# A change to a kernel

A Trainium2 kernel in raw Bass. Each change is traced through the code before it is run; then its result is given, and at the end why.

## The inputs

From the reference program:

~~~python
D_MODEL = 1024
BATCH = 1
SEQ = 512
DEPTH = 1
CHUNK = 64
Q_BLOCK = 128
CONV_DIM = D_MODEL // 2
CONV_WIDTH = 3
N_HEADS = 8
NOPE_DIM = 64
ROPE_DIM = 32
V_DIM = 64
Q_LORA = 384
KV_LORA = 256
ROPE_THETA = 10000.0
D_FF = 2816
PLE_DIM = 256
EPS = 1e-6
QK_DIM = NOPE_DIM + ROPE_DIM
SPLIT_SIZES = (CONV_DIM, CONV_DIM, CONV_DIM, Q_LORA, KV_LORA, ROPE_DIM, D_MODEL, D_MODEL)
N_IN = CONV_DIM * 3 + Q_LORA + KV_LORA + ROPE_DIM + 2 * D_MODEL
DEPTH_2 = 2
N_A_LAYERS = DEPTH_2 // 2
N_B_LAYERS = DEPTH_2 - N_A_LAYERS
MEM_LEN = 256
MEM_HEADS = 4
MEM_HEAD_DIM = 64
MEM_W = MEM_HEADS * MEM_HEAD_DIM
MIX_W = D_MODEL
MAIN_W = MIX_W - MEM_W
GLA_HEADS = 4
GLA_DV = MAIN_W // GLA_HEADS
GLA_DK = GLA_DV // 2
GLA_RANK = 16
GLA_GATE_NORM = 16.0
GLA_CHUNK = 16
NSA_HEADS = 12
NSA_GROUPS = 4
NSA_HEAD_DIM = MAIN_W // NSA_HEADS
NSA_REP = NSA_HEADS // NSA_GROUPS
CMP_BLOCK = 32
CMP_STRIDE = 16
CMP_HIDDEN = 128
SEL_BLOCK = 64
SEL_TOPK = 16
WINDOW = 512
Q_BLOCK_2 = 64
def setup_inputs(seed=0):
    out = dict(first_inputs(seed))
    for name, value in second_inputs(seed + 1).items():
        if name != "x":
            out[name + "_2"] = value
    return out
def setup_inputs(seed=0):
    import zlib
    import numpy as np
    out = dict(_drawn_inputs(seed))
    spreads = {}
    factors = {'g_q_lat': 8.0,
     'g_kv_lat': 7.558,
     'b_ffn_conv': 7.341,
     'mem_2': 2.972,
     'norm_mix_2': 8.0,
     'norm_mem_2': 8.0,
     'w_mem_kv_2': 2.954,
     'norm_ffn_2': 8.0,
     'conv_b_2': 8.0,
     'gla_w_gate_up_2': 4.158,
     'gla_b_gate_2': 37.217,
     'gla_out_norm_2': 8.0,
     'kv_norm_2': 24.841,
     'cmp_pos_2': 32.265,
     'cmp_b1_2': 176.815,
     'cmp_b2_2': 200.0,
     'rel_bias_2': 12.988,
     'final_norm_2': 22.89}
    for name, (base, spread) in spreads.items():
        noise = np.random.default_rng([zlib.crc32(name.encode()), seed]).standard_normal(out[name].shape)
        drawn = base * np.exp(spread * noise) if base else spread * noise
        out[name] = jnp.asarray(drawn.astype(out[name].dtype))
    for name, factor in factors.items():
        out[name] = (out[name] * factor).astype(out[name].dtype)
    return out
~~~

## The kernel

This version passes the check below. Parts that the changes do not touch are left out, as marked.

~~~python
from contextlib import ExitStack
import numpy as np
import concourse.bass as bass
from concourse import mybir
P = 128
S = 512
TT = S // P
D = 1024
KD = D // P
EPS = 1e-6
NEG = -1e30
CONV = 512
KC_ = CONV // P
# ... lines 14 to 18 left out
F_DIM = 2816
KF_ = F_DIM // P
# ... lines 21 to 31 left out
RING = 4
RAW = 2
UNIT = 1024
# ... lines 35 to 40 left out
WIDE = 3
# ... lines 42 to 53 left out
    units, at = [], UNIT
# ... lines 55 to 61 left out
def _cols(w, first, n=P):
    out = []
    for k in range(-(-w.shape[0] // P)):
        b = np.zeros((P, P), np.float32)
        rows = w[k * P:(k + 1) * P, first:first + n]
# ... lines 67 to 71 left out
def weight_units(a):
    u = []
    def tiles(w, firsts, n=P):
        u.extend(_pack([b for f in firsts for b in _cols(w, f, n)]))
    def spread(cols_, order=range(KD)):
        u.extend(_pack([c[k] for k in order for c in cols_[:WIDE]] + sum(cols_[WIDE:], [])))
# ... lines 78 to 93 left out
    at = 3 * CONV
# ... lines 95 to 152 left out
    at, where = 0, {}
# ... lines 154 to 170 left out
        at = COL[name] + shift
# ... lines 172 to 194 left out
        at = COL[f"pos{i}"]
        out[:, at:at + LP] = a["cmp_pos_2"][i].reshape(LP, P).T
        at = COL[f"w2_{i}"]
# ... lines 198 to 213 left out
def rows(a):
# ... lines 215 to 240 left out
    sums, masks = [(t > i) | (i == P - 1)], [np.eye(P)]
# ... lines 242 to 272 left out
    def did(self, ins, sem, wait=True):
# ... lines 274 to 280 left out
    def at(self, sem):
        n = self.n.get(sem, 0)
        if self.loop is None:
            return n
        i, start, per = self.loop
        return i * per[sem] + n if sem in per else n
# ... lines 287 to 289 left out
        _, start, per = self.loop
        for sem, n in self.n.items():
# ... lines 292 to 295 left out
def build_program(nc, weights, x_t, p_t, mem_t, cols, rws, positions, rel, wgate, consts, chunk, buckets,
# ... lines 297 to 304 left out
    whi = fix("whi", [P, RING, UNIT], F32R)
    wlo = fix("wlo", [P, RING, UNIT], F32R)
    h = fix("h", [P, KD, S])
    x_at = base[0]
    xhi = fix("xhi", [P, KD, S], F32R)
    xlo = fix("xlo", [P, KD, S], F32R)
    col = fix("col", [P, N_COL])
    row = fix("row", [P, N_ROW])
# ... lines 313 to 332 left out
    def put(name, shape, at, dt=F32):
# ... lines 334 to 337 left out
    fhi = put("fhi", [P, KF_, S], 0, F32R)
    flo = put("flo", [P, KF_, S], 44 * KB, F32R)
# ... lines 340 to 361 left out
    y_d = nc.alloc_sbuf_tensor_at("y_d", [P, KD, S], F32, offset=x_at + 16 * KB)
# ... lines 363 to 412 left out
    acc = ctx.enter_context(nc.psum_tensor("acc", [P, 4, S], F32))
# ... lines 414 to 437 left out
    sem = {n: ctx.enter_context(nc.semaphore(n)) for n in names}
    loaded = [ctx.enter_context(nc.semaphore(f"w_loaded{j}")) for j in range(RING)]
    in_x = [ctx.enter_context(nc.semaphore(f"in_x{j}")) for j in range(4)]
    mark = {}
# ... lines 442 to 477 left out
    class Plan:
# ... lines 479 to 503 left out
        def bank(self, item):
            return (item + self.shift) % 4
# ... lines 506 to 517 left out
        before, (a0, a1) = c["latest"], place(c, k)
# ... lines 519 to 523 left out
        before, x = c["held"], c["items"][e][j]
# ... lines 525 to 533 left out
    def _(sp):
# ... lines 535 to 544 left out
        for j in range(RAW, RING):
            sp.wait_ge(sem["w_split"], j - RAW + 1)
            load(j, j)
        with sp.Fori(1, N_UNITS // RING) as i:
            for j in range(RING):
                sp.wait_ge(sem["w_split"], i * RING + (j - RAW + 1))
                load(i * RING + j, j)
        for unit in range(N_UNITS // RING * RING, N_UNITS):
            sp.wait_ge(sem["w_split"], unit - RAW + 1)
# ... lines 554 to 559 left out
    def _(pool):
        def split(unit, j, turn, used):
            pool.wait_ge(loaded[j], turn)
            if used is not None:
                pool.wait_ge(sem["w_used"], used)
            pool.sem_inc(sem["w_open"], 1)
            nc.gpsimd.tensor_scalar(whi[:, j, :], wraw[:, j % RAW, :], 1.0, 1.0, ALU.mult, ALU.mult).then_inc(sem["w_hi"], 1)
            pool.wait_ge(sem["w_hi"], unit + 1)
            nc.gpsimd.tensor_tensor(wlo[:, j, :], wraw[:, j % RAW, :], plain(whi[:, j, :]),
                                    ALU.subtract).then_inc(sem["w_split"], 1)
        def split_part(j, part, hi, lo, at):
            nc.gpsimd.tensor_scalar(whi[:, j, part], wraw[:, j, part], 1.0, 1.0, ALU.mult, ALU.mult).then_inc(sem[hi], 1)
# ... lines 572 to 598 left out
        def add_squares(made, first, last):
            for k in range(first, last):
# ... lines 601 to 604 left out
                else:
                    pool.wait_ge(sem["ss_added"], made + k)
                    ins = nc.gpsimd.tensor_tensor(sqsum[:, :], sqsum[:, :], of, ALU.add)
                ins.then_inc(sem["ss_added"], 1)
        def normalise(plan, s):
            for c, j in [(c, j) for c in plan.couples for j in range(TT)]:
                pool.wait_ge(sem["r_ready"], (c["item"] + 2 * j) // 2 + 1)
                for e in range(2):
                    x = c["items"][e][j]
                    p_ = s[:, 2 * c["slot"] + e, x["off"]:x["off"] + x["n"]]
                    r = stat[:, c["slot"], 2, 2 * j + e:2 * j + e + 1]
# ... lines 616 to 623 left out
        splits(RAW, U_LATENT + RING - 1)
        normalise(plan_a, s_a)
        splits(U_LATENT + RING - 1, U_UP0 + WIDE)
        add_squares(SQ_UP0, 0, KD // 2)
        splits(U_UP0 + WIDE, U_UP0 + WIDE + 1)
        add_squares(SQ_UP0, KD // 2, KD)
        splits(U_UP0 + WIDE + 1, U_GLA + WIDE)
        add_squares(SQ_GLA, 0, KD // 2)
        splits(U_GLA + WIDE, U_GLA + WIDE + 1)
        add_squares(SQ_GLA, KD // 2, KD)
        splits(U_GLA + WIDE + 1, U_MEMORY + RING - 1)
# ... lines 635 to 639 left out
        for pair in range(2):
# ... lines 641 to 643 left out
            nc.gpsimd.tensor_tensor(xlo[:, 6 + pair, :], mo[:, pair, :], plain(xhi[:, 6 + pair, :]), ALU.subtract)\
                .then_inc(sem["mo_ready"], 1)
        splits(U_MEMORY + RING - 1, U_BRANCH - 2)
# ... lines 647 to 659 left out
    def _(pe):
        t = 0
        un = 0
        xs = 0
# ... lines 664 to 666 left out
        def bank(tile, n=S, p=P):
            return acc[0:p, tile % 4, 0:n]
# ... lines 669 to 672 left out
        def again(count):
            pe.wait_ge(sem["acc_free"], t - 2)
            for _ in range(count):
                nc.tensor.matmul(bank(t - 3), fhi[:, 0, 0:P], fhi[:, 1, :], start=True, stop=True)
        def open_tile(tile, turn=None):
            if turn is not None:
                pe.wait_ge(sem["acc_free"], turn)
            elif tile >= 4:
                pe.wait_ge(sem["acc_free"], tile - 3)
        def three(o, a_hi, a_lo, b_hi, b_lo, start, stop, begins=False, done=None):
            m = nc.tensor.matmul(o, a_hi, b_hi, start=start, stop=False)
            if begins:
                m.then_inc(sem["w_used"], 1)
            nc.tensor.matmul(o, a_lo, b_hi, start=False, stop=False)
            m = nc.tensor.matmul(o, a_hi, b_lo, start=False, stop=stop)
            if done is not None:
                m.then_inc(done, 1)
        def spread(x_hi, x_lo, arrivals=None, between=None, order=range(KD), begun=(), apart=0, early=None):
            nonlocal t, un
            if arrivals is None:
                arrivals = {k: xs + k + 1 for k in range(KD)}
            for turn, k in enumerate(order):
                if between and k in between:
                    between[k]()
                if k in arrivals:
                    pe.wait_ge(sem["x_ready"], arrivals[k])
                for m in range(WIDE):
                    if (turn, m) in begun:
                        continue
                    if turn == 0 and m >= apart:
                        open_tile(t + m - apart)
                    piece = turn * WIDE + m
                    if early and piece in early:
                        pe.wait_ge(sem["w_first"], early[piece])
                    elif piece % 8 == 0 or (early and piece in (2 * WIDE, 12)):
                        pe.wait_ge(sem["w_split"], un + 1)
                    slot, c = un % RING, piece % 8 * P
                    three(sc[:, m, :] if m < apart else bank(t + m - apart), whi[:, slot, c:c + P], wlo[:, slot, c:c + P], x_hi[:, k, :],
                          x_lo[:, k, :], turn == 0, turn == KD - 1, piece % 8 == 0 and un > 0,
                          (sem["apart_ready"] if m < apart else sem["acc_ready"]) if turn == KD - 1 else None)
                    un += piece % 8 == 7
            t += WIDE - apart
        def stationary(x_hi, x_lo, kts, tiles, n=S, fresh=0, late=None, between=None, release=False):
            nonlocal t, un
            piece = 0
            for m in range(tiles):
                open_tile(t)
                for k in range(kts):
                    if piece % 8 == 0:
                        pe.wait_ge(sem["w_split"], un + 1)
                    if m == 0 and k < fresh and (late is None or k == 0 or k > late):
                        pe.wait_ge(sem["x_ready"], xs + (k if late is None else max(k, late)) + 1)
                    if between and (m, k) in between:
                        between[m, k]()
                    slot, c = un % RING, piece % 8 * P
                    three(bank(t, n), whi[:, slot, c:c + P], wlo[:, slot, c:c + P], x_hi[:, k, 0:n],
                          x_lo[:, k, 0:n], k == 0, k == kts - 1, piece % 8 == 0 and un > 0,
                          sem["acc_ready"] if k == kts - 1 else
                          sem["x_free"] if release and m == tiles - 1 else None)
                    piece += 1
                    if piece % 8 == 0 or (m == tiles - 1 and k == kts - 1):
# ... lines 734 to 736 left out
        def hidden(j):
            nonlocal t
            open_tile(t)
            for k in range(LP):
                m = nc.tensor.matmul(bank(t, NG * NCMP), w1[:, 2 * j + k // 8, k % 8 * P:(k % 8 + 1) * P], zw[j][:, k, :],
                                     start=k == 0, stop=k == LP - 1)
            m.then_inc(sem["acc_ready"], 1)
            t += 1
        def led(x_hi, x_lo, kts, tiles):
            nonlocal t, un
            order = [(m, k) for k in range(kts) for m in range(WIDE)] + [(m, k) for m in range(WIDE, tiles) for k in range(kts)]
            for piece, (m, k) in enumerate(order):
                if k == 0:
                    open_tile(t + m)
                if m == 0:
                    pe.wait_ge(sem["x_ready"], xs + k + 1)
                if piece % 8 == 0:
                    pe.wait_ge(sem["w_split"], un + 1)
                slot, c = un % RING, piece % 8 * P
                three(bank(t + m), whi[:, slot, c:c + P], wlo[:, slot, c:c + P], x_hi[:, k, :], x_lo[:, k, :],
# ... lines 757 to 762 stand in the diff
            assert groups % 4 == 0
            with pe.Fori(0, turns) as i:
                for m in range(groups):
                    open_tile(t + m, i * groups + (t + m - 3))
                    for k in range(kts):
                        unit = m * per + k // 8
                        if k % 8 == 0:
                            pe.wait_ge(sem["w_split"], i * (groups * per) + (un + unit + 1))
                        if fresh and m == 0 and k in fresh:
                            pe.wait_ge(sem["x_ready"], fresh[k])
                        slot, c = (un + unit) % RING, k % 8 * P
                        three(bank(t + m), whi[:, slot, c:c + P], wlo[:, slot, c:c + P], x_hi[:, k, :],
                              x_lo[:, k, :], k == 0, k == kts - 1, k % 8 == 0,
                              sem["acc_ready"] if k == kts - 1 else None)
            t += turns * groups
            un += turns * groups * per
        def moving(x_hi, x_lo, kts, n, tiles=TT, release=False):
            nonlocal t, un
            per = UNIT // n
            for k in range(kts):
                if k % per == 0:
                    pe.wait_ge(sem["w_split"], un + 1)
                slot, c = un % RING, k % per * n
                for i in range(tiles):
                    if k == 0:
                        open_tile(t + i)
                    a = slice(i * P, (i + 1) * P)
                    three(bank(t + i, n), x_hi[:, k, a], x_lo[:, k, a], whi[:, slot, c:c + n],
                          wlo[:, slot, c:c + n], k == 0, k == kts - 1, k % per == 0 and i == 0,
                          sem["acc_ready"] if k == kts - 1 else
                          sem["x_free"] if release and i == tiles - 1 else None)
                if k % per == per - 1 or k == kts - 1:
                    un += 1
            t += tiles
        def narrow(o, w, width, done):
            strips = P // width
            for k in range(KD):
                g = k % strips
                m = nc.tensor.matmul(o[g * width:(g + 1) * width, :], w[:, k, :], h[:, k, :], start=k < strips,
                                     stop=k >= KD - strips, skip_group_check=True)
            m.then_inc(done, 1)
        def half_moving(half):
            nonlocal t, un
            for i in range(2):
                open_tile(t + i)
            for k in range(KD):
                if k % 4 == 0:
                    pe.wait_ge(sem["w_split"], un + k // 4 + 1)
                slot, c = (un + k // 4) % RING, k % 4 * 256
                for i in range(2):
                    a = slice((2 * half + i) * P, (2 * half + i + 1) * P)
                    three(bank(t + i, 256), xhi[:, k, a], xlo[:, k, a], whi[:, slot, c:c + 256],
                          wlo[:, slot, c:c + 256], k == 0, k == KD - 1, half and k % 4 == 0 and i == 0,
                          sem["acc_ready"] if k == KD - 1 else None)
            un += 2 * half
            t += 2
        def sum_features(n, tiles=TT, last=None, meanwhile=None):
            nonlocal bc, ss
# ... lines 821 to 828 left out
            for i in range(tiles):
                m = nc.tensor.matmul(pv[:, i:i + 1], sqsum[:, i * P:(i + 1) * P], ones[:, 0:1],
                                     start=last is None or i == 0, stop=last is None, skip_group_check=True)
            if meanwhile is not None:
                meanwhile()
            if last is not None:
                pe.wait_ge(sem["sq_ready"], N_SQUARES)
                for i in range(tiles):
                    m = nc.tensor.matmul(pv[:, i:i + 1], last[:, i * P:(i + 1) * P], ones[:, 0:1],
                                         start=False, stop=True, skip_group_check=True)
            m.then_inc(sem["bc_ready"], 1)
            bc += 1
        def spread_roots(of, tiles=TT, o=pv, done="rs_ready"):
# ... lines 842 to 845 left out
        def memory(layer, sums, roots):
            nonlocal t, un, xs
            _, m_hi, m_lo = mem[layer]
            mark["mem", layer] = t
            for k in range(KD):
                pe.wait_ge(sem["x_ready"], xs + k + 1)
                if k % 2 == 0:
                    pe.wait_ge(sem["w_split"], un + 1)
                if k == sums:
                    sum_features(KD)
                if k == roots:
                    spread_roots(root_t)
                slot, c = un % RING, k % 2 * (UNIT // 2)
                first, last = k == 0, k == KD - 1
                done = sem["acc_ready"] if last else None
                for i in range(2):
                    if first:
                        open_tile(t + i)
                    w = slice(c + i * P, c + (i + 1) * P)
                    three(bank(t + i, MEM), whi[:, slot, w], wlo[:, slot, w], m_hi[:, k, :], m_lo[:, k, :],
                          first, last, k % 2 == 0 and i == 0, done)
                w = slice(c + 2 * P, c + UNIT // 2)
                for i in range(2):
                    if first:
                        open_tile(t + 2 + i)
                    a = slice(i * P, (i + 1) * P)
# ... lines 872 to 876 left out
        def compressed_scores(j):
# ... lines 878 to 886 left out
            m.then_inc(sem["acc_ready"], 1)
            t += 1
        def compressed_turn(j):
# ... lines 890 to 892 left out
            for i in range(TT):
                part = slice(i * P, (i + 1) * P)
                m = nc.tensor.transpose(sc[:, j % 2, part], s_c[:, j, part], ident)
            m.then_inc(sem["ct_ready"], 1)
        def query_part(k):
            nonlocal un
            if k == 0:
                pe.wait_ge(sem["w_split"], un + 1)
                pe.wait_ge(sem["rs_taken"], bc)
                pe.wait_ge(sem["o_free"], pairs_done)
            slot, w = un % RING, slice(k * P, (k + 1) * P)
            three(pv[:, :], whi[:, slot, w], wlo[:, slot, w], xhi[:, k, :], xlo[:, k, :], k == 0, k == KD - 1, k == 0,
                  sem["mq_ready"] if k == KD - 1 else None)
            un += k == KD - 1
        def branch_part(k):
            if k == 0:
                pe.wait_ge(sem["rs_taken"], bc)
            slot, c = (un - 1) % RING, (KC_ + k) * P
            three(pv[:, :], whi[:, slot, c:c + P], wlo[:, slot, c:c + P], yhi[:, k, :], ylo[:, k, :], k == 0, k == KC_ - 1,
                  done=sem["ya_ready"] if k == KC_ - 1 else None)
        def attention(plan, s, pts, between=None, meanwhile=None):
            nonlocal pairs_done
# ... lines 915 to 919 left out
            def scores(n, j):
                c, g = plan.couple(n), n * TT + j
                if between and g in between:
                    between[g]()
                for e in range(2):
                    item = c["item"] + 2 * j + e
                    if item - plan.first["item"] < 4:
                        pe.wait_ge(sem["acc_free"], opened - (opened - 1 - plan.bank(item)) % 4)
                    else:
                        pe.wait_ge(sem["s_ready"], item - 3)
                for e in range(2):
                    x = c["items"][e][j]
                    nc.tensor.matmul(acc[:, plan.bank(c["item"] + 2 * j + e), 0:x["n"]], x["q"][0], x["k"], start=True,
# ... lines 933 to 935 left out
            def turn(c, k):
                for e in range(2):
# ... lines 938 to 946 left out
                    for b, a in enumerate(blocks):
                        m = nc.tensor.transpose(sc[:, e, b * P:(b + 1) * P], s[:, 2 * c["slot"] + e, a:a + P], ident)
                    m.then_inc(sem["t_ready"], 1)
            def values(c, k):
                nonlocal pairs_done
                last = k == len(c["turns"][0]) - 1
# ... lines 953 to 958 left out
                if last and c["compressed"] is not None:
                    pair = c["compressed"]
                    pe.wait_ge(sem["pc_ready"], pair // 2 + 1)
                    nc.tensor.matmul(o, vcw[:, pair, :], pt_c[pair // 2], start=False, stop=False, skip_group_check=True)
                for part in range(len(c["turns"][0][k])):
                    size = P * len(c["turns"][0][k][part]["src"])
                    for e in range(2):
                        m = nc.tensor.matmul(o[e * 64:e * 64 + 64, S - size:S], c["turns"][e][k][part]["v"],
                                             pts[:, e, c0:c0 + size], start=c["opens"] and k == 0,
                                             stop=c["closes"] and last, skip_group_check=True)
                    c0 += size
                m.then_inc(sem["pv_done"], 1)
                pairs_done += last and c["closes"]
# ... lines 972 to 981 left out
                    turn(b, 1)
                    if not c:
                        values(b, 0)
                if c:
                    scores(n, 2)
                    scores(n, 3)
                if third(b):
                    turn(b, 2)
                if c and third(a):
                    values(a, 2)
                if c and b:
                    values(b, 0)
                if b:
                    values(b, 1)
# ... lines 996 to 1002 stand in the diff
            xs += KD
# ... lines 1004 to 1011 stand in the diff
        pe.wait_ge(sem["hi_ready"], 1)
        idle(N_IDLE[1])
        pe.wait_ge(sem["w_first"], 1)
        idle(N_IDLE[2])
        spread(xhi, xlo, early={0: 2, WIDE: 4, 8: 6})
        pe.wait_ge(sem["in_const"], 16)
        xs += KD
        stationary(xhi, xlo, KD, 1, between={(0, 2): lambda: sum_features(KD), (0, 4): lambda: spread_roots(root_t)})
        stationary_loop(xhi, xlo, 2)
        pe.wait_ge(sem["in_rel"], 16)
        pe.wait_ge(sem["in_bk"], 16)
        for n0, n1 in ((0, S), (S, TW)):
            open_tile(t)
            nc.tensor.matmul(bank(t, n1 - n0, NH), relv[0:BUCKETS + 1, 0:NH], bk[0:BUCKETS + 1, n0:n1],
                             start=True, stop=True).then_inc(sem["acc_ready"], 1)
            t += 1
        stationary_loop(xhi, xlo, 2)
        stationary(xhi, xlo, KD, 2, between={(0, 2): lambda: sum_features(3), (0, 6): lambda: spread_roots(root_t),
                                             (1, 2): lambda: sum_features(2), (1, 6): lambda: spread_roots(root_t)})
        stationary_loop(xhi, xlo, 3)
        xs += KC_
        mark["q"] = t
        stationary(lathi[:, 0:3, :], latlo[:, 0:3, :], 3, HA * QK // P, fresh=3)
        xs += 3
        pe.wait_ge(sem["x_ready"], xs + 2)
        xs += 2
        moving(lathi[:, 3:5, :], latlo[:, 3:5, :], 2, HA * VD)
        mark["k"] = t
        stationary(lathi[:, 3:5, :], latlo[:, 3:5, :], 2, 4)
        stationary(yhi, ylo, KC_, KD - 1)
        pe.wait_ge(sem["qkv_ready"], 2)
        pe.wait_ge(sem["rot_placed"], 16 * 2 * HA)
        assert un == U_LATENT
        attention(plan_a, s_a, pt_a, {LAG * TT: lambda: pe.wait_ge(sem["ya_taken"], 1)},
                  {g: lambda g=g: branch_part(g) for g in range(KC_)})
        mark["mix"] = t
        led(yhi, ylo, KC_, KD)
        xs += HA // 2
        stationary(xhi, xlo, KD, KD, fresh=KD, between={(3, 0): lambda: sum_features(KD, MEM // P),
# ... lines 1051 to 1057 stand in the diff
        stationary(p_hi, p_lo, 2, KD, between={(3, 0): lambda: sum_features(KD), (4, 0): lambda: spread_roots(root_t)})
        mark["ple"] = t
        spread(xhi, xlo)
        xs += KD
        stationary(xhi, xlo, KD, 5)
        memory(1, 3, 5)
        spread(xhi, xlo)
        xs += KD
        def low_rank():
            pe.wait_ge(sem["wn_ready"], 1)
            narrow(sc[:, 0, :], wn, QUAD, sem["lr_raw"])
            spread_roots(rstd_t)
        stationary(xhi, xlo, KD, 1, between={(0, 2): lambda: sum_features(KD), (0, 4): low_rank})
        stationary(xhi, xlo, KD, 2)
        pe.wait_ge(sem["lr_ready"], 1)
        pe.wait_ge(sem["in_wg"], 16 * (P // QUAD))
        for i in range(TT):
            open_tile(t)
            nc.tensor.matmul(bank(t, GH * GDK), lr[:, i * P:(i + 1) * P], wg[:, :],
                             start=True, stop=True).then_inc(sem["acc_ready"], 1)
            t += 1
        stationary(xhi, xlo, KD, 2)
        for hd in range(GH):
            open_tile(t)
            for i in range(TT):
                w = slice(i * P, (i + 1) * P)
                m = nc.tensor.matmul(acc[:, t % 4, w], kg[0:GDK, hd, w], qg[0:GDK, hd, w], start=True, stop=True)
            m.then_inc(sem["acc_ready"], 1)
            t += 1
        def memory_scores(pair, half):
            nonlocal t
            for e in range(2):
                open_tile(t + e)
            for i in range(2):
                for e in range(2):
                    p = slice(e * MDH, (e + 1) * MDH)
# ... lines 1094 to 1096 left out
                    if i:
                        m.then_inc(sem["acc_ready"], 1)
# ... lines 1099 to 1109 left out
        def memory_values(pair):
            nonlocal t
            open_tile(t)
            for b in range(2):
                for e in range(2):
                    pe.wait_ge(sem["mc_ready"], 4 * pair + 2 * b + e + 1)
                for e in range(2):
                    hd = 2 * pair + e
                    m = nc.tensor.matmul(acc[e * MDH:(e + 1) * MDH, t % 4, :], mv[0][:, b, hd * MDH:(hd + 1) * MDH],
                                         pt_m[:, e, b, :], start=b == 0, stop=b == 1, skip_group_check=True)
            m.then_inc(sem["acc_ready"], 1)
            t += 1
            mark["memory", pair] = t
        def filler():
            nonlocal halves
            half_moving(halves % 2)
            halves += 1
            mark["filled", halves] = t
        def decays(turn):
            nonlocal e_done
# ... lines 1130 to 1132 left out
            for b in range(2):
                for i in range(TT // 2 if part < 4 else TT):
# ... lines 1135 to 1141 left out
                    a = slice(hd * GDK, (hd + 1) * GDK)
# ... lines 1143 to 1146 left out
        def products(turn):
            nonlocal t
            part, hd = G_ROUNDS[turn]
            for j in range(2 if part < 4 else 0):
                lv, fb = 2 * part + j, f[0:GDK, hd, j, :]
                open_tile(t)
# ... lines 1153 to 1164 left out
                m.then_inc(sem["acc_ready"], 1)
                t += 1
                mark["placed", hd] = t
        def additions(hd):
            nonlocal t
            pe.wait_ge(sem["kout_ready"], hd + 1)
            pe.wait_ge(sem["acc_free"], mark["filled", 6])
            for tiles in ((0, 1), (2,)):
# ... lines 1173 to 1177 left out
                m.then_inc(sem["acc_ready"], 1)
# ... lines 1179 to 1195 left out
        for turn in range(len(G_ROUNDS)):
# ... lines 1197 to 1204 left out
        def gla_out(i):
# ... lines 1206 to 1213 left out
            for hd in range(GH):
                vcols = slice(hd * GDV, (hd + 1) * GDV)
                if i == 0:
                    pe.wait_ge(sem["acc_free"], mark["placed", hd])
# ... lines 1218 to 1224 left out
        def og_turn(i):
            nonlocal t
            pe.wait_ge(sem["og_ready"], i + 1)
            for first, last in ((0, 4), (4, 6)):
# ... lines 1229 to 1232 left out
                m.then_inc(sem["acc_ready"], 1)
                t += 1
        def memory_pieces():
            pe.wait_ge(sem["w_split"], un + 1)
# ... lines 1237 to 1253 left out
        stationary(xhi, xlo, KD, 5, release=True)
# ... lines 1255 to 1258 left out
        stationary(xhi, xlo, KD, 5, between={(0, 0): lambda: sum_features(KD),
                                             (0, 2): lambda: spread_roots(rstd_t)})
# ... lines 1261 to 1271 left out
        narrow(bank(t), wn2, P // 2, sem["acc_ready"])
# ... lines 1273 to 1275 left out
        nc.tensor.matmul(bank(t, NG * NCMP, NDH), C("w2_0", 0, NDH), hid[:, 0, 0:NG * NCMP], start=True,
                         stop=True).then_inc(sem["acc_ready"], 1)
# ... lines 1278 to 1283 left out
        m.then_inc(sem["acc_ready"], 1)
# ... lines 1285 to 1291 left out
        m.then_inc(sem["acc_ready"], 1)
# ... lines 1293 to 1309 left out
        stationary(xhi, xlo, KD, 5, release=True)
        mark["free", "nffn2"] = t
        feed_forward(True)
        sum_features(KD - 1, last=sq[:, 0, :], meanwhile=lambda: again(N_AGAIN[0]))
# ... lines 1314 to 1318 left out
    def _(dve):
# ... lines 1320 to 1325 left out
        V = nc.vector
        def take(p=P, cols_=S):
            i = t if n.loop is None else n.loop[0] * n.loop[2][sem["acc_free"]] + t
            dve.wait_ge(sem["acc_ready"], i + 1)
            return acc[0:p, t % 4, 0:cols_]
        def give(ins):
            nonlocal t
            n.did(ins, sem["acc_free"])
            t += 1
        def did(ins):
            n.did(ins, sem["dve_step"])
        def split(hi, lo, src, gain=None):
            if gain is None:
                did(V.tensor_copy(hi, src))
                n.did(V.tensor_tensor(lo, src, plain(hi), ALU.subtract), sem["x_ready"])
            else:
                did(V.tensor_scalar(hi, src, gain, None, ALU.mult))
                n.did(V.scalar_tensor_tensor(lo, src, gain, plain(hi), ALU.mult, ALU.subtract),
                      sem["x_ready"])
        def add_square(first, cols_=S, of=None):
            nonlocal sqs
# ... lines 1347 to 1350 left out
            else:
                dve.wait_ge(sem["ss_added"], sqs)
                ins = V.tensor_tensor(sqsum[:, 0:cols_], sqsum[:, 0:cols_], s, ALU.add)
            n.did(ins, sem["ss_added"], False)
            sqs += 1
        def invert(of=root_t):
            nonlocal rs
# ... lines 1358 to 1363 left out
        def roots(to):
            invert()
            factor(to[:, :])
        def stage(gain, before):
            for k in range(KD):
                before(k)
                split(xhi[:, k, :], xlo[:, k, :], h[:, k, :], C(gain, k))
                add_square(k == 0, of=sqbanks)
        def lows(gain, first, last):
            if first == 0:
                mark["x", gain] = n.at(sem["x_ready"])
            for k in range(first, last):
                dve.wait_ge(sem["hi_ready"], his + k + 1)
                n.did(V.tensor_tensor(xlo[:, k, :], ebank[k % 2], plain(xhi[:, k, :]), ALU.subtract), sem["x_ready"])
        def entry(gain, apart=0):
            nonlocal his
            for k in range(KD - 1):
                if k < apart:
                    dve.wait_ge(sem["apart_ready"], k + 1)
                    n.did(V.tensor_tensor(h[:, k, :], h[:, k, :], sc[:, k, :], ALU.add), sem["src_ready"])
# ... lines 1384 to 1392 left out
        def stage_after(y, post, gain, squares=True, meanwhile=None, inverted=False):
            nonlocal his, sqs
# ... lines 1395 to 1397 left out
            for k in range(KD + 1):
                if k < KD:
# ... lines 1400 to 1403 left out
                    n.did(V.tensor_tensor(to, to, h[:, k, :], ALU.add), sem["src_ready"], False)
                    if k == KD - 1:
                        n.tell(sem["rs_taken"])
                if k:
                    dve.wait_ge(sem["hi_ready"], his + k)
                    high, low, of = plain(xhi[:, k - 1, :]), xlo[:, k - 1, :], ebank[(k - 1) % 2]
                    if gain is None:
                        ins = V.tensor_tensor(low, of, high, ALU.subtract)
                    else:
                        ins = V.scalar_tensor_tensor(low, of, C(gain, k - 1), high, ALU.mult, ALU.subtract)
                    n.did(ins, sem["x_ready"])
                if meanwhile and k in meanwhile:
                    meanwhile[k]()
            if squares:
                sqs += KD
            his += KD
        def residual(k):
# ... lines 1421 to 1429 stand in the diff
            roots(rstd)
            did(V.memset(u[:, :, 0:2], 0.0))
            per = {sem["acc_free"]: 4, sem["u_ready"]: 4, sem["dve_step"]: 4, sem["c_ready"]: 4,
                   sem["fm_ready"]: 2, sem["x_ready"]: 2}
            c0 = COL[which]
            a0 = ffn_seen[0]
            with dve.Fori(0, KF_ // 2) as i:
                n.enter(i, per)
                def low(pair):
                    hi, lo = (to[:, bass.ds(i * 2 + pair, 1), :].rearrange("p a n -> p (a n)") for to in (fhi, flo))
                    dve.wait_ge(sem["fh_ready"], i * 2 + (a0 * 2 + pair + 1))
                    n.did(V.tensor_tensor(lo, fprod, plain(hi), ALU.subtract), sem["x_ready"])
                for pair in range(2):
                    for half in range(2):
                        src = take()
                        give(V.tensor_tensor(u[:, half, 2:], src, rstd[:, :], ALU.mult))
                        n.tell(sem["u_ready"])
                    if pair:
                        low(0)
                    for half in range(2):
                        j = 2 * pair + half
                        w = [col[:, bass.ds(i * 16 + (c0 + 8 * pair + 4 * half + tap), 1)] for tap in range(2)]
                        dve.wait_ge(sem["a_ready"], i * 4 + (a0 * 4 + j + 1))
                        c = conv[half]
                        did(V.scalar_tensor_tensor(c, u[:, half, 1:S + 1], w[1], c, ALU.mult, ALU.add))
                        n.did(V.scalar_tensor_tensor(c, u[:, half, 0:S], w[0], c, ALU.mult, ALU.add),
                              sem["c_ready"])
                    dve.wait_ge(sem["v_ready"], i * 2 + (a0 * 2 + pair + 1))
                    n.did(V.tensor_tensor(fprod, sq[:, 0, :], conv[1], ALU.mult), sem["fm_ready"])
                low(1)
            n.leave(KF_ // 2)
            t_add(4 * (KF_ // 2 - 1))
            ffn_seen[0] += KF_ // 2
        ffn_seen = [0]
        def t_add(k):
            nonlocal t
            t += k
        def softmaxes(plan, s, pts, between=None):
            def scored(at, j):
                if between and at * TT + j in between:
                    between[at * TT + j]()
                c = plan.couple(at)
                for e in range(2):
# ... lines 1473 to 1476 left out
                    n.did(V.tensor_tensor_reduce(s[:, 2 * c["slot"] + e, x["off"]:x["off"] + x["n"]],
                                                 acc[:, plan.bank(item), 0:x["n"]], x["bias"], 1.0, 3e38, ALU.add, ALU.min,
                                                 stat[:, c["slot"], 0, 2 * j + e:2 * j + e + 1]), sem["s_ready"], False)
            def inverted(c, j):
                dve.wait_ge(sem["p_ready"], c["item"] + 2 * j + 2)
                n.did(V.reciprocal(stat[:, c["slot"], 2, 2 * j:2 * j + 2], stat[:, c["slot"], 1, 2 * j:2 * j + 2]),
# ... lines 1483 to 1489 left out
            def output(c):
# ... lines 1491 to 1496 left out
                n.did(V.tensor_tensor(lo[:, tile, :], of, plain(hi[:, tile, :]), ALU.subtract),
                      sem["x_ready"])
# ... lines 1499 to 1522 left out
        def memory_low(layer, k):
            if k == 0:
                mark["memory x", layer] = n.at(sem["x_ready"])
            dve.wait_ge(sem["mm_ready"], KD * layer + k + 1)
            n.did(V.tensor_tensor(mem[layer][2][:, k, :], ebank[k % 2][:, 0:MEM], plain(mem[layer][1][:, k, :]),
                                  ALU.subtract), sem["x_ready"])
        def memory_out(layer):
# ... lines 1530 to 1532 left out
            for i in range(2):
                n.tell(sem["acc_free"])
# ... lines 1535 to 1539 left out
        add_square(False, of=ebank[2:])
# ... lines 1541 to 1565 left out
        def conv_low(i):
            dve.wait_ge(sem["yh_ready"], i + 1)
            n.did(V.tensor_tensor(ylo[:, i, :], conv[i % 2], plain(yhi[:, i, :]), ALU.subtract), sem["x_ready"])
        for i in range(KC_):
# ... lines 1570 to 1577 left out
            did(V.scalar_tensor_tensor(c, prod[:, 1:S + 1], C("conv_a", 3 * i + 1), c, ALU.mult, ALU.add))
            did(V.scalar_tensor_tensor(c, prod[:, 0:S], C("conv_a", 3 * i), c, ALU.mult, ALU.add))
# ... lines 1580 to 1605 left out
        roots(rstd2)
# ... lines 1607 to 1618 left out
        rot, swapped = slice(NOPE, QK), slice(QK, P)
        did(V.tensor_copy(tmp[rot, :], kpe[swapped, :]))
        did(V.tensor_tensor(kpe[rot, :], kpe[rot, :], tmp[rot, :], ALU.add))
# ... lines 1622 to 1628 left out
        n.did(V.tensor_tensor(sq[:, 0, :], sq[:, 0, :], tmp[:, :], ALU.add), sem["rot_ready"], False)
        n.did(V.tensor_tensor(sq[:, 1, :], sq[:, 1, :], rstd2[:, :], ALU.subtract), sem["rot_ready"], False)
        for i in range(HA // 2):
            dve.wait_ge(sem["q_copied"], i + 1)
            n.tell(sem["acc_free"])
# ... lines 1634 to 1636 left out
        for i in range(0, 4, 2):
# ... lines 1638 to 1641 left out
            n.tell(sem["acc_free"])
# ... lines 1643 to 1654 left out
        def mixed_low(i):
            dve.wait_ge(sem["mh_ready"], i + 1)
            give(V.tensor_tensor(xlo[:, i, :], acc[:, (t0 + i) % 4, :], plain(xhi[:, i, :]), ALU.subtract))
            n.tell(sem["x_ready"])
        for i in range(KD):
            a = acc[:, (t0 + i) % 4, :]
            dve.wait_ge(sem["acc_ready"], t0 + i + 1)
            dve.wait_ge(sem["sig_ready"], KD + i + 1)
            did(V.tensor_tensor(a, a, sg[:, KD + i, :], ALU.mult))
            n.did(V.tensor_tensor(a, a, sg[:, i, :], ALU.add), sem["mix_ready"])
            if i:
                mixed_low(i - 1)
        mixed_low(KD - 1)
        dve.wait_ge(sem["dist_out"], 16)
        for k in range(KD):
            memory_low(0, k)
            add_square(k == 0, MEM, of=ebank[2:])
        invert(rstd_mt)
        factor(rstd_m[:, :])
        gather_down(y_o)
        stage_after(y_o, "mix_post", "ffn_pre", meanwhile={1: lambda: memory_out(0)})
        feed_forward("ffn0")
# ... lines 1677 to 1683 stand in the diff
                dve.wait_ge(sem["e_copied"], k + 1)
                n.tell(sem["acc_free"])
        embedded(0, 4)
        stage_after(y_d, "ffn_post", None, squares=False, inverted=True,
                    meanwhile={1: lambda: embedded(4, 6), 2: lambda: embedded(6, 7), 3: lambda: embedded(7, KD)})
        t_add(KD)
        for k in range(KD):
            dve.wait_ge(sem["ple_sig"], k + 1)
            give(V.tensor_tensor(e[:, k, :], e[:, k, :], take(), ALU.mult))
            n.tell(sem["src_ready"])
            memory_low(1, k)
            if k:
                add_square(k == 1, of=sqbanks)
        add_square(False, of=sqbanks)
# ... lines 1698 to 1705 left out
        def queries(i):
            a, own, third = take(), slice(0, GDK), slice(i * QUAD, (i + 1) * QUAD)
# ... lines 1708 to 1711 left out
        def keys(i):
            a, own, third = take(), slice(0, GDK), slice(i * QUAD, (i + 1) * QUAD)
# ... lines 1714 to 1722 left out
        for i in range(TT):
            give(V.tensor_tensor(la[:, i, :], take(P, GH * GDK), row[:, 0:GH * GDK], ALU.add))
# ... lines 1725 to 1734 left out
        def take_half():
            nonlocal halves
# ... lines 1737 to 1749 left out
        def memory_lowest(pair, half):
            for e in range(2):
                a = take()
                for j in range(2):
                    i = 2 * half + j
                    ins = V.tensor_tensor_reduce(s_m[pair][:, e, i, :], a[:, j * MEM:(j + 1) * MEM], zeros, 1.0,
                                                 3e38, ALU.add, ALU.min, stat[:, pair, 0, TT * e + i:TT * e + i + 1])
# ... lines 1757 to 1833 left out
        for turn in range(len(G_ROUNDS)):
# ... lines 1835 to 1854 left out
        def og_out(i):
            nonlocal his
            for first, last in ((0, 4), (4, 6)):
# ... lines 1858 to 1863 left out
                n.tell(sem["x_ready"])
# ... lines 1865 to 1896 left out
        for part in range(2):
# ... lines 1898 to 1902 left out
        for part in range(2):
# ... lines 1904 to 1906 left out
        n.n[sem["acc_free"]] += TT
# ... lines 1908 to 2003 left out
    def _(act):
# ... lines 2005 to 2024 left out
        def ahead(gain, first, last, released=True):
            nonlocal freed
            for k in range(first, last):
# ... lines 2028 to 2030 left out
                elif released:
                    act.wait_ge(sem["acc_ready"], mark["free", gain])
                if k >= 2:
                    act.wait_ge(sem["x_ready"], mark["x", gain] + k - 1)
# ... lines 2035 to 2053 left out
        def memory_ahead(layer, k):
            raw, gain = mem[layer][0][:, k, :], C(f"nmem{layer}", k)
            act.wait_ge(sem[f"in_mem{layer}"], 16)
            act.wait_ge(sem["x_ready"], mark["memory x", layer] + max(0, k - 1))
            n.did(A.activation(ebank[k % 2][:, 0:MEM], raw, ACT.Identity, scale=gain), sem["act_step"], False)
            n.did(A.activation(mem[layer][1][:, k, :], raw, ACT.Identity, scale=gain), sem["mm_ready"], False)
        def memory_values(layer):
            for i in range(2):
                tile = mark["mem", layer] + 2 + i
                act.wait_ge(sem["acc_ready"], tile + 1)
                n.did(A.activation(mv[layer][:, i, :], acc[:, tile % 4, 0:MH * MDH], ACT.Identity, scale=rstd_mt[:, i:i + 1]),
                      sem["mv_ready"], False)
        def squares(tiles, to=None):
# ... lines 2067 to 2076 left out
        def feed_forward(which, func):
            nonlocal fed
            c0 = COL[which]
            warm(func)
            per = {sem["a_ready"]: 4, sem["v_ready"]: 2, sem["fh_ready"]: 2}
            with act.Fori(0, KF_ // 2) as i:
                n.enter(i, per)
                for pair in range(2):
                    for half in range(2):
                        j = 2 * pair + half
                        w2, b = (col[:, bass.ds(i * 16 + (c0 + 8 * pair + 4 * half + x), 1)] for x in (2, 3))
                        act.wait_ge(sem["u_ready"], i * 4 + (4 * fed + j + 1))
                        n.did(A.activation(conv[half], u[:, half, 2:], ACT.Identity, scale=w2, bias=b),
                              sem["a_ready"])
                    act.wait_ge(sem["c_ready"], i * 4 + (4 * fed + 2 * pair + 1))
                    n.did(A.activation(sq[:, 0, :], conv[0], func), sem["v_ready"])
                    act.wait_ge(sem["fm_ready"], i * 2 + (2 * fed + pair + 1))
                    n.did(A.activation(fhi[:, bass.ds(i * 2 + pair, 1), :].rearrange("p a n -> p (a n)"), fprod,
                                       ACT.Copy), sem["fh_ready"])
            n.leave(KF_ // 2)
            fed += KF_ // 2
        def softmaxes(plan, s, pts, between=None):
# ... lines 2099 to 2134 left out
        def tiles(x, count=KD):
# ... lines 2136 to 2180 left out
        def pair(to, tile, first, scale):
            act.wait_ge(sem["acc_ready"], tile + 1)
# ... lines 2183 to 2197 left out
        def write_distances():
            act.wait_ge(sem["vr_ready"], 1)
            act.wait_ge(sem["w_split"], U_LATENT + RING - 1)
# ... lines 2201 to 2205 left out
        for i in range(KD):
            act.wait_ge(sem["mix_ready"], i + 1)
            n.did(A.activation(xhi[:, i, :], acc[:, (mark["mix"] + i) % 4, :], ACT.Copy), sem["mh_ready"])
# ... lines 2209 to 2220 left out
        act.wait_ge(sem["acc_ready"], mark["up0"])
# ... lines 2222 to 2224 left out
        act.wait_ge(sem["acc_ready"], mark["down0"])
        load(mem[1][0][:, :, :], mem_t, "in_mem1")
        def embedded(first, last):
            for k in range(first, last):
                tile = mark["down0"] + k
                act.wait_ge(sem["acc_ready"], tile + 1)
# ... lines 2231 to 2243 left out
        for k in range(KD + 1):
            if k < KD:
                tile = mark["ple"] + k
                act.wait_ge(sem["acc_ready"], tile + 1)
# ... lines 2248 to 2280 left out
        def memory_copied(pair):
            for b in range(2):
                for e in range(2):
                    act.wait_ge(sem["mt_ready"], 4 * pair + 2 * b + e + 1)
                    if pair:
                        act.wait_ge(sem["acc_ready"], mark["memory", pair - 1])
# ... lines 2287 to 2296 left out
        for turn in range(len(G_ROUNDS)):
# ... lines 2298 to 2312 left out
        for i in range(TT):
            if i + 1 < TT:
                og_squares(i + 1)
            for first, last in ((0, 4), (4, 6)):
                tile = mark["og"] + 2 * i + first // 4
                act.wait_ge(sem["acc_ready"], tile + 1)
# ... lines 2319 to 2346 left out
        for i in range(TT):
            tile = mark["vs"] + i
            act.wait_ge(sem["acc_ready"], tile + 1)
            for j in range(2):
# ... lines 2351 to 2354 left out
                else:
                    n.did(ins, sem["acc_free"], False)
# ... lines 2357 to 2403 left out
    sums, masks = decay_tables()
# ... lines 2405 to 2428 left out
~~~

## The check

Each version is built for the chip and then run in the instruction-level simulator with its race detector on. The run must end, and the outputs must be finite and agree with the reference within bounds. A version can fail by a data race, a semaphore race, a deadlock, NaN or inf, wrong values, a read of memory that it has not written, or a refusal by the build. The simulator fills memory that was never written with NaN and refuses most reads of bytes that still belong to an earlier tile.

## Change 1, to the kernel above

~~~diff
--- before.py
+++ after.py
@@ -757,6 +757,26 @@
                       k == 0, k == kts - 1, piece % 8 == 0, sem["acc_ready"] if k == kts - 1 else None)
                 un += piece % 8 == 7
             t += tiles
+        def stationary_by_rows(x_hi, x_lo, kts, tiles):
+            nonlocal t, un
+            for m in range(tiles):
+                open_tile(t)
+                open_tile(t + 1)
+                for k in range(kts):
+                    if k % 8 == 0:
+                        pe.wait_ge(sem["w_split"], un + 1)
+                    slot, c = un % RING, k % 8 * P
+                    for turn, (w, x) in enumerate(((whi, x_hi), (wlo, x_hi), (whi, x_lo))):
+                        for part in range(2):
+                            rows = slice(part * P // 2, (part + 1) * P // 2)
+                            p = nc.tensor.matmul(bank(t + part), w[rows, slot, c:c + P], x[rows, k, :], start=k == turn == 0,
+                                                 stop=k == kts - 1 and turn == 2)
+                            if k == kts - 1 and turn == 2:
+                                p.then_inc(sem["acc_ready"], 1)
+                        if turn == 0 and k % 8 == 0:
+                            p.then_inc(sem["w_used"], 1)
+                    un += k % 8 == 7 or k == kts - 1
+                t += 2
         def stationary_loop(x_hi, x_lo, turns, groups=4, kts=KD, fresh=None):
             nonlocal t, un
             per = -(-kts // 8)
@@ -996,7 +1016,7 @@
             pe.wait_ge(sem["s_ready"], plan.n["item"])
             pe.wait_ge(sem["act_copied"], plan.n["act"])
             pe.wait_ge(sem["dve_copied"], plan.n["dve"])
-        def feed_forward(squared):
+        def feed_forward(squared, by_rows=0):
             nonlocal xs
             squares, roots = lambda: sum_features(KD), lambda: spread_roots(root_t)
             spread(xhi, xlo, between={4: squares, 7: roots} if squared else None)
@@ -1004,8 +1024,10 @@
             stationary(xhi, xlo, KD, 1, between=None if squared else {(0, 2): squares, (0, 4): roots})
             stationary_loop(xhi, xlo, (U_FFN_UP - 4) // 4)
             up = t
-            stationary_loop(fhi, flo, KD // 4, kts=KF_,
+            stationary_loop(fhi, flo, KD // 4 - by_rows, kts=KF_,
                             fresh={k: xs + max(k, KF_ - 4) + 1 for k in (0, *range(KF_ - 3, KF_))})
+            if by_rows:
+                stationary_by_rows(fhi, flo, KF_, 4)
             xs += KF_
             return up
         idle(N_IDLE[0])
@@ -1051,7 +1073,7 @@
                                                         (3, 3): lambda: spread_roots(rstd_mt, MEM // P)})
         xs += KD
         memory(0, 2, 3)
-        mark["up0"] = feed_forward(False)
+        mark["up0"] = feed_forward(False, 1)
         mark["down0"] = t
         pe.wait_ge(sem["x_ready"], xs + 2)
         xs += 2
@@ -1421,9 +1443,14 @@
             ins = V.tensor_tensor(h[:, k, :], h[:, k, :], take(), ALU.add)
             give(ins)
             n.tell(sem["src_ready"])
-        def gather_down(y):
+        def gather_down(y, by_rows=0):
             for k in range(KD):
-                give(V.tensor_copy(y[:, k, :], take()))
+                if k < KD - by_rows:
+                    give(V.tensor_copy(y[:, k, :], take()))
+                else:
+                    give(V.tensor_copy(y[:, k, :], take()))
+                    dve.wait_ge(sem["acc_free"], n.at(sem["acc_free"]))
+                    give(V.tensor_tensor(y[:, k, :], y[:, k, :], take(), ALU.add))
                 n.tell(sem["src_ready"])
                 add_square(k == 0, of=sqbanks)
         def feed_forward(which):
@@ -1677,7 +1704,7 @@
         dve.wait_ge(sem["in_p"], 16)
         for k in range(2):
             split(p_hi[:, k, :], p_lo[:, k, :], p_f[:, k, :])
-        gather_down(y_d)
+        gather_down(y_d, 4)
         invert()
         def embedded(first, last):
             for k in range(first, last):
~~~

### Trace

1. The diff, hunk by hunk.
 - New `stationary_by_rows(x_hi, x_lo, kts, tiles)` on the tensor queue: touches `t`, `un`, `acc_free`, `w_split`, `w_used`, `acc_ready`, `whi`/`wlo` and two `acc` banks per output tile, with partition slices 0:64 and 64:128.
 - `feed_forward(squared, by_rows=0)`: signature only.
 - The down projection loop runs `KD // 4 - by_rows` turns, then optionally `stationary_by_rows(fhi, flo, KF_, 4)`.
 - The first feed-forward passes 1; the other two keep 0.
 - `gather_down(y, by_rows=0)`: the last `by_rows` tiles take two banks, a copy and then an in-place add, with an added wait on `acc_free`.
 - `gather_down(y_d, 4)` is the matching call; `gather_down(y_o)` is unchanged.

2. Tile counts. Before, the down projection made 2 turns × 4 groups = 8 tiles. Now it makes 1 × 4 = 4, then 4 × 2 = 8, which is 12. The vector side takes k = 0..3 once (4) and k = 4..7 twice (8), also 12. `mark["down0"] = t` is read after the new code, so the scalar engine's `tile = mark["down0"] + k` and `mark["ple"]` shift by 4 with it. Could banks chosen elsewhere, such as `(item + self.shift) % 4`, fall out of step? The shift is 4 tiles, so every later `t % 4` is unchanged.

3. Weight units. `KF_ = 22`, so `per = -(-22 // 8)` = 3 and the old loop used 2·4·3 = 24 units. The shorter loop uses 12. In the new function `un += k % 8 == 7 or k == kts - 1` fires at k = 7, 15 and 21: 3 per tile, 12 over four tiles, 24 in total. The slot is read before the increment: with base unit U, k = 0..7 use U % 4, k = 8..15 use (U+1) % 4, and k = 16..21 use (U+2) % 4 at columns 0..5·128. The next tile starts at U+3, as in the loop with `unit = m * per + k // 8`. The wait `w_split >= un + 1` comes at k = 0, 8 and 16.

4. `w_used`. The old code increments once per unit, on the first matmul. The new code has `if turn == 0 and k % 8 == 0: p.then_inc(sem["w_used"], 1)` after the part loop, so `p` is part 1 and there is one increment per unit. Can a slot be reopened while the previous unit is still read? The previous unit's last matmuls are turn 2, parts 0 and 1, both earlier in the queue than the incrementing one. The Trainium skill's page on TensorE says matmuls start and complete in program order, across row tiles too, and that one increment on the last tile's matmul is sound. The previous unit is therefore finished when the increment lands. The same matmul carries no second increment: `w_used` needs turn 0 and `acc_ready` needs turn 2 with k = 21.

5. Arithmetic. The pairs are (whi, x_hi), (wlo, x_hi), (whi, x_lo), the three products of `three`. Part 0 sums rows 0..63 and part 1 rows 64..127, and the two banks are added afterwards. `start=k == turn == 0` chains to k == turn and turn == 0, so it is true only at k = 0, turn 0, once for each part. `stop` is true at k = 21, turn 2. Each group has its own bank, so one start cannot clear the other's written bits. The output is `bank(t + part)`, [128, 512], exactly 2 KiB per partition, and all 128 partitions are written because c:c+P supplies 128 columns. No unwritten word remains.

6. Row tiles and banks. Both parts may run at once in the array. The danger named by the skill's PSUM page is two row tiles writing one bank and quadrant. Here the banks are t % 4 and (t+1) % 4, always different. With `t` advancing by 2, the pairs are {b, b+1}, {b+2, b+3}, {b, b+1}, {b+2, b+3}. The start partitions 0 and 64 are legal row positions, and both operands use the same `rows`. `whi[rows, slot, c:c + P]` and `x[rows, k, :]` are both F32R. The kernel already slices partitions e·64 for `memory_scores`, though the dtype there is not printed. The Trainium skill states no rule against a 64-row float32r matmul with 128 output columns; this is residual risk at the build.

7. Opening and freeing. Let T be the first tile of the new part. `open_tile(T)` waits for `acc_free >= T - 3` and `open_tile(T + 1)` for `T - 2`. The latter needs loop tiles T-4 and T-3 freed, and both were announced by `acc_ready` before. For the second pair, T+2 and T+3 need T-2 and T-1 freed, also loop tiles. The third pair needs T and T+1 freed. The vector engine takes T after `acc_ready >= T + 1`, frees it, then takes T+1 after T + 2 and frees it. Both were announced by part 0 and part 1 at k = 21. The last pair, T+6 and T+7, needs T+2 and T+3 freed. Every wait points backwards, so there is no cycle. While T is copied, the tensor engine may still finish part 1 in another bank, which is no collision.

8. `gather_down`. In the second branch the first `give` copies bank t and raises `t`; the next `take()` then names t+1, since the arguments are evaluated before that `give`. Is the read of `y[:, k, :]` in the add ordered after the copy? VectorE needs a semaphore for its own read-after-write; `dve.wait_ge(sem["acc_free"], n.at(sem["acc_free"]))` names the copy's increment. Is the value right? `give` goes through `n.did(ins, sem["acc_free"])`, whose body is not printed, but `at` outside a loop returns the running count `n`. The printed correction for frees by another engine, `n.n[sem["acc_free"]] += TT`, comes much later, in the second layer. The feed-forward loop registers `acc_free: 4` in `per` and leaves before this. Each earlier bank release is a `give` or an `n.tell`.

9. Consumers of `y_d`. `n.tell(sem["src_ready"])` still occurs once per k, after the final `give`. That `give` uses the default waiting form of `did`, as the old copy did, so squares read the finished sum. The add has one PSUM input and one SBUF input, both fp32 and both at partition 0, which is legal. `y_d` sits at `x_at + 16 * KB`; the new matmuls read only `fhi`, `flo` and the weights, so they do not touch it.

10. Freshness of `fhi`/`flo`. The `fresh` waits at k = 0, 19, 20 and 21 remain in the one remaining loop turn, m == 0, before the new code on the same queue. The last of them is `xs + 22`, so all 22 slices are written before any row-split read. `xs += KF_` still follows. `pe.Fori(0, 1)` is a one-trip loop with the same expressions; its waits give `0 * groups + ...`, the right values.

11. Reuse of memory after the projection. The scalar engine waits for `mark["down0"]`, now the count including the 12th tile. The 12th increment is on the last matmul, so `load(mem[1][0][:, :, :], mem_t, "in_mem1")` still follows all reads of `fhi` and `flo`. The inner name `rows` shadows only a module function inside this helper.

12. Weighing. Tile counts, units, semaphore totals and bank residues all agree. The riskiest new access is the pair of concurrent row-tile writes, closed by `bank(t + part)`; next is the in-place add, closed by the wait on `acc_free`. What remains is a possible build restriction on 64-row float32r operands, or a hidden line tied to the tile number. The forecast is a pass.

Verdict before the run: it passes the check (chance of passing: 86 in 100).

### Result

The version passed the check. It also gave the right result on a Trainium2 chip.

## Why change 1 passed

A near version failed with a data race:

~~~text
PsumBankConflict: PSUM bank conflict (core 0): PE WRITE(acc) and the earlier PE WRITE(acc) both use PSUM bank 1, partitions 0-31, and nothing orders them: the earlier instruction is PE instruction #1597 and engine PE is only synchronized with PE instructions through #1590. PSUM collision: two Tensor Engine matmuls from different row tiles (stationary operands at SBUF partitions 0 and 64, tiling mode 64x128) write the same PSUM bank quadrant (partitions 0-127 and 0-127) without ordering. The PE array runs different row tiles of one tiling mode concurrently; on trn2 this is NRT error 1004 (PSUM_COLLISION) at 4 or more fp32 columns per matmul and silently wrong sums at 1-2 columns.
[cut]
~~~

From that version to this one (the hunks that bear on the fault; 2 others are left out):

~~~diff
--- before.py
+++ after.py
@@ -713,38 +713,4 @@
                     un += piece % 8 == 7
             t += WIDE - apart
-        def spread_by_rows(x_hi, x_lo, between=None):
-            nonlocal t, un
-            upper, lower = slice(0, P // 2), slice(P // 2, P)
-            due = None
-            def product(rows, k, turn, m, signal):
-                slot, c = (un + (k * WIDE + m) // 8) % RING, (k * WIDE + m) % 8 * P
-                w, x = ((whi, x_hi), (wlo, x_hi), (whi, x_lo))[turn]
-                p = nc.tensor.matmul(bank(t + m), w[rows, slot, c:c + P], x[rows, k, :], start=k == turn == 0 and rows is upper,
-                                     stop=k == KD - 1 and turn == 2 and rows is lower, skip_group_check=True)
-                if signal is not None:
-                    p.then_inc(signal, 1)
-            for k in range(KD):
-                if between and k in between:
-                    if due is not None:
-                        product(lower, *due)
-                        due = None
-                    between[k]()
-                pe.wait_ge(sem["x_ready"], xs + k + 1)
-                crosses = any((k * WIDE + m) % 8 == 0 for m in range(WIDE)) and k
-                for turn in range(3):
-                    for m in range(WIDE):
-                        if turn == 0 and k == 0:
-                            open_tile(t + m)
-                        if turn == 0 and (k * WIDE + m) % 8 == 0:
-                            pe.wait_ge(sem["w_split"], un + (k * WIDE + m) // 8 + 1)
-                        product(upper, k, turn, m, sem["w_used"] if k == turn == m == 0 else None)
-                        if due is not None:
-                            product(lower, *due)
-                        last = turn == 2 and m == WIDE - 1
-                        due = k, turn, m, (sem["acc_ready"] if k == KD - 1 and turn == 2 else
-                                           sem["w_used"] if crosses and last else None)
-            product(lower, *due)
-            t += WIDE
-            un += KD * WIDE // 8
         def stationary(x_hi, x_lo, kts, tiles, n=S, fresh=0, late=None, between=None, release=False):
             nonlocal t, un
@@ -792,4 +758,24 @@
                 un += piece % 8 == 7
             t += tiles
+        def stationary_by_rows(x_hi, x_lo, kts, tiles):
+            nonlocal t, un
+            for m in range(tiles):
+                open_tile(t)
+                open_tile(t + 1)
+                for k in range(kts):
+                    if k % 8 == 0:
+                        pe.wait_ge(sem["w_split"], un + 1)
+                    slot, c = un % RING, k % 8 * P
+                    for turn, (w, x) in enumerate(((whi, x_hi), (wlo, x_hi), (whi, x_lo))):
+                        for part in range(2):
+                            rows = slice(part * P // 2, (part + 1) * P // 2)
+                            p = nc.tensor.matmul(bank(t + part), w[rows, slot, c:c + P], x[rows, k, :], start=k == turn == 0,
+                                                 stop=k == kts - 1 and turn == 2)
+                            if k == kts - 1 and turn == 2:
+                                p.then_inc(sem["acc_ready"], 1)
+                        if turn == 0 and k % 8 == 0:
+                            p.then_inc(sem["w_used"], 1)
+                    un += k % 8 == 7 or k == kts - 1
+                t += 2
         def stationary_loop(x_hi, x_lo, turns, groups=4, kts=KD, fresh=None):
             nonlocal t, un
@@ -1031,14 +1017,16 @@
             pe.wait_ge(sem["act_copied"], plan.n["act"])
             pe.wait_ge(sem["dve_copied"], plan.n["dve"])
-        def feed_forward(squared):
+        def feed_forward(squared, by_rows=0):
             nonlocal xs
             squares, roots = lambda: sum_features(KD), lambda: spread_roots(root_t)
-            spread_by_rows(xhi, xlo, {4: squares, 7: roots} if squared else None)
+            spread(xhi, xlo, between={4: squares, 7: roots} if squared else None)
             xs += KD
             stationary(xhi, xlo, KD, 1, between=None if squared else {(0, 2): squares, (0, 4): roots})
             stationary_loop(xhi, xlo, (U_FFN_UP - 4) // 4)
             up = t
-            stationary_loop(fhi, flo, KD // 4, kts=KF_,
+            stationary_loop(fhi, flo, KD // 4 - by_rows, kts=KF_,
                             fresh={k: xs + max(k, KF_ - 4) + 1 for k in (0, *range(KF_ - 3, KF_))})
+            if by_rows:
+                stationary_by_rows(fhi, flo, KF_, 4)
             xs += KF_
             return up
@@ -1456,7 +1444,12 @@
             give(ins)
             n.tell(sem["src_ready"])
-        def gather_down(y):
+        def gather_down(y, by_rows=0):
             for k in range(KD):
-                give(V.tensor_copy(y[:, k, :], take()))
+                if k < KD - by_rows:
+                    give(V.tensor_copy(y[:, k, :], take()))
+                else:
+                    give(V.tensor_copy(y[:, k, :], take()))
+                    dve.wait_ge(sem["acc_free"], n.at(sem["acc_free"]))
+                    give(V.tensor_tensor(y[:, k, :], y[:, k, :], take(), ALU.add))
                 n.tell(sem["src_ready"])
                 add_square(k == 0, of=sqbanks)
~~~

The likeliest break was two row tiles writing one PSUM bank. `stationary_by_rows` splits each product into rows 0:64 and 64:128, which the array may run concurrently. Each half goes to `bank(t + part)`, so banks t % 4 and (t + 1) % 4 always differ. A bank passes to a later pair only after `open_tile`'s wait on `acc_free`, which VectorE raises after it has read the finished group. The halves are added in `gather_down`, with `dve.wait_ge(sem["acc_free"], n.at(sem["acc_free"]))` between the copy and the in-place add.

The near version's `spread_by_rows` sent both `upper` and `lower` to `bank(t + m)`. It delayed each `lower` product by one position through `due`, so adjacent instructions used different banks, yet the two halves sharing a bank stood only two or three instructions apart (three in the steady sequence), with no semaphore ordering one after the other. The message names row tiles 0 and 64 on bank 1, and PE #1597 with synchronization only through #1590. The later instruction is not named; a `lower` product following an `upper` one is likely.

The deciding rule comes from the PSUM page and the message: different row tiles of one tiling mode may not write one bank and quadrant unordered. Queue order alone does not suffice. The near version was not run on a chip as far as is shown; the message gives error 1004 for this width.

The trace in hindsight. The forecast was right. Step 6 decided it: different row tiles get different banks, and step 7 closes the reuse through `acc_free`. Recounted: 12 tiles on both sides, 24 weight units, fresh waits at k = 0, 19, 20 and 21. Step 8's "Each earlier bank release is a `give` or an `n.tell`" and the bodies of `did` and `tell` in steps 8 and 9 rest on left-out lines. The result settles the doubt in step 6 about 64-row F32R operands: the build accepted them, and the chip run gave the right result.

To carry over. When a matmul is split into row tiles of one tiling mode, check that the halves write different PSUM banks or quadrants, or that a wait or an explicit drain orders them, and that each bank is reused only after its finished group has been read, as the `acc_free` waits ensure here; interleaving other matmuls of that tiling mode between two halves on one bank does not order them.
